# A change to a kernel

A Trainium2 kernel in raw Bass. Each change is traced through the code before it is run; then its result is given, and at the end why.

## The inputs

From the reference program:

~~~python
D_MODEL = 2048
BATCH = 1
SEQ = 512
DEPTH = 2
MIX_WIDTH = D_MODEL
EPS = 1e-6
BLOCK = 128
NEG = -1e30
SWA_WIDTH = MIX_WIDTH // 2
SWA_HEAD_DIM = 64
SWA_Q_HEADS = SWA_WIDTH // SWA_HEAD_DIM
SWA_KV_HEADS = 2
SWA_GROUP = SWA_Q_HEADS // SWA_KV_HEADS
WINDOW = 128
MLA_WIDTH = MIX_WIDTH - SWA_WIDTH
MLA_V_DIM = 128
MLA_HEADS = MLA_WIDTH // MLA_V_DIM
MLA_NOPE_DIM = 128
MLA_ROPE_DIM = 64
MLA_QK_DIM = MLA_NOPE_DIM + MLA_ROPE_DIM
Q_LORA_RANK = 384
KV_LORA_RANK = 256
ROPE_THETA = 10000.0
A_Q = SWA_Q_HEADS * SWA_HEAD_DIM
A_KV = SWA_KV_HEADS * SWA_HEAD_DIM
A_GATE = SWA_WIDTH
B_GATE = MLA_WIDTH
IN_WIDTH = A_Q + 2 * A_KV + A_GATE + Q_LORA_RANK + KV_LORA_RANK + MLA_ROPE_DIM + B_GATE
DEPTH_2 = 1
N_META = 16
SB_HEADS = 8
SB_HEAD_DIM = D_MODEL // 16
SB_WIDTH = SB_HEADS * SB_HEAD_DIM
POOL_WINDOWS = (2, 4, 8, 16)
POOL_GROUPS = len(POOL_WINDOWS)
POOL_WIDTH = D_MODEL // 2
POOL_GROUP_DIM = POOL_WIDTH // POOL_GROUPS
Q_BLOCK = 128
RMS_EPS = 1e-6
def setup_inputs(seed=0):
    out = dict(first_inputs(seed))
    for name, value in second_inputs(seed + 1).items():
        if name != "x":
            out[name + "_2"] = value
    return out
def setup_inputs(seed=0):
    import zlib
    import numpy as np
    out = dict(_drawn_inputs(seed))
    spreads = {}
    factors = {'attn_norm_g': 6.916,
     'swa_sinks': 3.745,
     'q_a_norm_g': 8.0,
     'kv_a_norm_g': 8.0,
     'meta_tokens_2': 4.388,
     'norm_gain_2': 5.622,
     'final_gain_2': 2.845}
    for name, (base, spread) in spreads.items():
        noise = np.random.default_rng([zlib.crc32(name.encode()), seed]).standard_normal(out[name].shape)
        drawn = base * np.exp(spread * noise) if base else spread * noise
        out[name] = __import__('jax').numpy.asarray(drawn.astype(out[name].dtype))
    for name, factor in factors.items():
        out[name] = (out[name] * factor).astype(out[name].dtype)
    return out
~~~

## The kernel

This version passes the check below. Parts that the changes do not touch are left out, as marked.

~~~python
from contextlib import ExitStack
import concourse.bass as bass
from concourse import mybir
import numpy as np
P = 128
D = 2048
T = 512
KT = D // P
NB = T // P
META = 16
TM = T + META
SWA_GROUPS = 4
MLA_HEADS = 8
ROPE = 64
SB_HEADS = 8
POOL_WINDOWS = (2, 4, 8, 16)
EPS = 1e-6
RAW = 2
RING = 3
MASKED = -1e30
SWA_SCALE = 64.0 ** -0.5
MLA_SCALE = 192.0 ** -0.5
SB_SCALE = 128.0 ** -0.5
C_KA, C_GA, C_CQ, C_CKV, C_KR, C_GB = 1024, 1280, 2304, 2688, 2944, 3008
C2_U, C2_GP, C2_MA, C2_MP = 4096, 5120, 6144, 8192
ALU = mybir.AluOpType
ACT = mybir.ActivationFunctionType
F32 = mybir.dt.float32
F32R = mybir.dt.float32r
AX_X = mybir.AxisListType.X
SCORE_AT = {"swa": (0, 128, 384, 640), "mla": (0, 128, 384, 768), "sb": (0, 144, 416, 816)}
PT_AT = {"swa": (0, 256, 512, 768), "mla": (0, 512, 896, 1152), "sb": (0, 512, 896, 1152)}
PT_COLS = {"swa": 896, "mla": 1280, "sb": 1280}
SB_COLS = 1344
EARLY_READS = {"mla0": range(5), "mla1": range(2), "swa": (0, 1), "sb": (0, 1, 2)}
def plan_groups():
    groups = []
    def group(kind, l, i, ktiles, outs, **more):
        groups.append({**dict(kind=kind, l=l, i=i, chunks=[ktiles[a:a + 2] for a in range(0, len(ktiles), 2)],
                              outs=outs, banks=(0, 1, 2, 3)), **more})
    full = list(range(KT))
    for l in range(2):
        group("cq", l, 0, full, ["cq0", "cq1", "cq2", "kr"])
        group("ckv", l, 0, full, ["ckv0", "ckv1", "k", "v"])
        for i in range(SWA_GROUPS):
            group("swa", l, i, full, ["q0", "q1", "g0", "g1"])
        for i in range(2):
            group("gb", l, i, full, ["g0", "g1", "g2", "g3"])
        for h in range(0, MLA_HEADS, 2):
            group("mla0", l, h // 2, [], ["qn", "qr both", "kn", "v both, half the tokens", "v, other half"],
                  banks=(0, 1, 2, 3, 0))
            group("mla1", l, h // 2, [], ["qn", "kn"], banks=(2, 3))
        for i in range(4):
            group("wo", l, i, full, ["x0", "x1", "x2", "x3"])
    for h in range(SB_HEADS):
        group("sb", 2, h, full, ["q", "k", "v", "g"])
    for i in range(4):
        group("pool", 2, i, full, ["u0", "u1", "g0", "g1"])
    for i in range(8):
        group("mix", 2, i, full, ["a0", "a1", "p0", "p1"])
        group("up", 2, i, list(range(8)), ["a0", "a1", "p0", "p1"])
    for i in range(4):
        group("wo", 2, i, full, ["x0", "x1", "x2", "x3"])
    return groups
def plan_steps():
    groups = plan_groups()
# ... lines 67 to 69 left out
    def chunk(g, what, kts):
        chunks.append((g, what, kts))
        return len(chunks) - 1
    def later(gap, *step):
        rank = {"values": 1, "hi": 2, "output": 2, "read": 3, "mla_norm": 4, "gate_log": 5, "x_rest": 6}.get(step[0], 0)
        waiting.append((slot[0] + gap, rank, number[0], step))
        number[0] += 1
    def product(n, a, m, first, last):
        kind = groups[n]["kind"]
        steps.append(("mm", n, a, m, first, last))
        if last and m in EARLY_READS.get(kind, ()):
            if kind in ("mla0", "mla1"):
                if m < 3:
                    steps.append(("hi", n, m))
                else:
                    later(5 - m, "hi", n, m)
            lag = {1: 1, 3: 3, 4: 2}.get(m) if kind == "mla0" else None
            if lag is None:
                steps.append(("read", n, m))
            else:
                later(lag, "read", n, m)
        slot[0] += 1
        for item in sorted(w for w in waiting if w[0] <= slot[0]):
            steps.append(item[3])
            waiting.remove(item)
    def head(kind, l, h, e, gaps):
        j = len(heads)
        heads.append(dict(kind=kind, l=l, h=h, e=e, j=j))
        for gap, name in gaps:
            later(gap, name, j)
# ... lines 100 to 107 left out
    for n, g in enumerate(groups):
        kind, l, i = g["kind"], g["l"], g["i"]
        if kind == "cq" or (kind == "sb" and i == 0):
            later(26 if n == 0 else 12, "sum_x", l)
        if kind in ("mla0", "mla1"):
# ... lines 113 to 122 left out
        else:
            last = len(g["chunks"]) - 1
            for c, kts in enumerate(g["chunks"]):
                a = chunk(n, kind, kts)
                for m in range(4):
                    product(n, a, m, c == 0, c == last)
                if kind in ("sb", "pool"):
                    steps.append(("meta", n, a, c))
                if kind == "gb" and i == 1 and c == 2:
                    steps.append(("fetch_latents", l, a))
                if kind == "mix" and i == 7 and c < 7:
                    steps.append(("fetch_merged", a, c))
# ... lines 135 to 140 left out
        if kind not in ("mla0", "mla1"):
# ... lines 142 to 150 left out
        if kind == "ckv":
            later(8, "norm_latent", l, 1)
            later(22, "swa_values", l)
        if kind == "swa":
            for k in range(4):
                at = 1 + 7 * k
                head("swa", l, 2 * i + k // 2, k % 2, [(at, "swa_scores"), (at + 5, "transpose"), (at + 7, "values")])
        if kind == "mla0":
            head("mla", l, 2 * i, 0, [(1, "mla_scores"), (1, "mla_norm"), (4, "transpose"), (7, "values"),
                                      (10, "output")])
# ... lines 161 to 163 left out
        if kind in ("sb", "pool"):
# ... lines 165 to 169 left out
        if kind == "pool":
            later(4, "pool", n)
        if kind in ("swa", "gb", "sb", "pool", "mix"):
            at = (4, 7, 10) if kind == "swa" else (2, 4, 6)
            for k in range(4 if kind == "gb" and i == 1 else 1):
                if kind == "gb" and i == 1:
                    at = ((4, 7, 9), (11, 13, 15), (22, 28, 30), (32, 38, 40))[k]
# ... lines 177 to 181 left out
    for at, step in enumerate(steps):
# ... lines 183 to 191 left out
def hybrid_program(nc, a, out):
    groups = plan_groups()
# ... lines 194 to 196 left out
    for gi, g in enumerate(groups):
# ... lines 198 to 204 left out
    for step in steps:
        if step[0] in ("mm", "meta"):
# ... lines 207 to 214 left out
    for c, (gi, what, kts) in enumerate(chunks):
        if what != "pool_w":
            group_done[gi] = chunk_done[c]
    def tile(kind, l, i, m):
        return tile_no[group_at[kind, l, i], m]
# ... lines 220 to 225 left out
    first_sb = next(h["j"] for h in heads if h["kind"] == "sb")
    y_count = {(h["kind"], h["l"], h["h"]): h["y0"] + 1 for h in heads}
    x_scr = [nc.dram_tensor(f"x_scr{l}", (D, T), F32, kind="Internal").ap() for l in range(2)]
    latent_scr = nc.dram_tensor("latent_scr", (2, P, 6 * 2 * T), F32, kind="Internal").ap()
    merged_scr = nc.dram_tensor("merged_scr", (KT, P, 2 * T), F32, kind="Internal").ap()
    with ExitStack() as ctx:
        def sb(name, shape, dt=F32):
            return ctx.enter_context(nc.sbuf_tensor(name, shape, dt))
        def sem(name):
            return ctx.enter_context(nc.semaphore(name))
        act_in = sb("act_in", [P, KT, 2, T], F32R)
        mixed_at = nc.sbuf_base
        mixed = sb("mixed", [P, KT, 2, T], F32R)
# ... lines 239 to 244 left out
        probs = sb("probs", [P, SB_COLS])
        probs2 = sb("probs2", [P, SB_COLS])
        buf = sb("buf", [P, 4, T])
        tmp, gate = buf[:, 0:2, :], buf[:, 2:4, :]
# ... lines 249 to 269 left out
        bank = [ctx.enter_context(nc.psum_tensor(f"bank{i}", [P, T], F32)) for i in range(4)]
        work = [ctx.enter_context(nc.psum_tensor(f"work{i}", [P, T], F32)) for i in range(3)]
        o_bank = ctx.enter_context(nc.psum_tensor("o_bank", [P, T], F32))
        G_ATTN = (0, 16)
        G_NORM2, G_FINAL1, G_FINAL2, G_BOTH = 32, 48, 64, 80
        G_LATENT = ((96, 99), (101, 104))
        G_POOL = 106
        a_flat = act_in[:, :, :, :].rearrange("p k s t -> p (k s t)")
        def latent(i):
            return act_in[:, i, :, :]
        kr_mla = act_in[:, 5, :, :]
        def qn_mla(h):
            return act_in[:, 6 + h % 2, :, :]
        def kn_mla(h):
            return act_in[:, 8 + h % 2, :, :]
        def qr_mla(pair):
            return act_in[:, 10 + pair % 2, :, :]
        def v_mla(pair):
            at = (12 + 2 * (pair % 2)) * 2 * T
            return a_flat[:, at:at + 4 * T].rearrange("p (s b c) -> p s b c", s=2, b=NB)
        def mla_dst(g, m):
            if g["kind"] == "mla1":
                return (qn_mla, kn_mla)[m](1)
            if m < 3:
                return (qn_mla(0), qr_mla(g["i"]), kn_mla(0))[m]
            return v_mla(g["i"])[:, :, 2 * (m - 3):2 * (m - 3) + 2, :].rearrange("p s b c -> p s (b c)")
        y_flat = mixed[:, 8:16, :, :].rearrange("p k s t -> p (k s t)")
        k_swa = y_flat[:, 6144:7168].rearrange("p (s t) -> p s t", s=2)
        v_swa = y_flat[:, 0:1536].rearrange("p (s b c) -> p s b c", s=2, b=NB)
        k_sb = y_flat[:, 0:2 * TM].rearrange("p (s t) -> p s t", s=2)
        q_sb = y_flat[:, 1056:2080].rearrange("p (s t) -> p s t", s=2)
# ... lines 301 to 305 left out
        def x_slot(m):
            return (probs, probs2)[m % 4 // 2][:, T * (m % 2):T * (m % 2) + T]
        def root_buf(n):
            return gate[:, 1, 0:META] if n == META else probs2[:, T:T + n]
        causal, strict = gate[:, 0, 0:P], gate[:, 0, P:2 * P]
        meta = gate[:, 0, 2 * P:2 * P + KT * META].rearrange("p (k t) -> p k t", k=KT)
        def gate_views(gi, part):
            kind = groups[gi]["kind"]
            if kind == "sb":
                return [(gate[:, 0:1, :], tmp[:, 0:1, :])]
            if kind == "gb" and groups[gi]["i"] == 1:
                return [(buf[:, part:part + 1, :], (acc, acc2, sq, r_x)[part][:, :].unsqueeze(1))]
            if kind in ("mix", "gb"):
                return [(buf[:, 2 * k:2 * k + 2, :], mix_gate(k)) for k in range(2)]
            return [(gate[:, :, :], tmp[:, :, :])]
        def mix_gate(k):
            return (probs, probs2)[k][:, 0:2 * T].rearrange("p (k t) -> p k t", k=2)
# ... lines 323 to 327 left out
        tile_ready = sem("tile_ready")
# ... lines 329 to 345 left out
        v_seq = sem("v_seq")
        s_seq = sem("s_seq")
# ... lines 348 to 358 left out
        gate_in = sem("gate_in")
# ... lines 360 to 374 left out
        def score_bank(kind, i):
            if kind == "sb":
                return (work[1][:, 0:128], work[1][:, 128:384], work[2][:, 0:384], work[1][:, :])[i]
            return (work[0][:, 0:128], work[0][:, 128:384], work[1][:, 0:384], work[2][:, :])[i]
        def turn_bank(kind, b):
            return work[((1, 2, 1) if kind == "sb" else (1, 2, 0))[b]]
        def turn_banks(kind, name):
            return {"swa": (0, 1), "mla": (0, 1, 2), "sb": (0, 1) if name == "transpose" else (2,)}[kind]
        LATENTS = 6 * 2 * T
        const_loads = [(a["ident"], ident[:, :]), (a["ones"], ones[:, :]),
                       (a["delta"], delta[:, :]), (a["cos"], cos[:, :]), (a["sin"], sin[:, :]),
                       (a["causal"], causal), (a["strict"], strict),
# ... lines 387 to 389 left out
        N_CONST = len(const_loads)
        def sq_count(k):
            return k + max(0, min(k - 2 * KT, KT))
        def x_source(l, m):
            src = a["xT"] if l == 0 else x_scr[l - 1]
            return src[m * P:(m + 1) * P, :]
        def pieces(c):
# ... lines 397 to 399 left out
            nk, k0 = len(kts), kts[0]
            def rows(w, c0, width):
                return w[k0 * P:(k0 + nk) * P, c0:c0 + width].rearrange("(k p) c -> p k c", p=P)
            if what == "q_b":
# ... lines 404 to 446 left out
        def width(c):
            what = chunks[c][1]
            if groups[chunks[c][0]]["kind"] == "mla1":
                return 128
            return {"q_b": 256, "kv_b": 384, "pool_w": 256}.get(what, 512)
        def n_k(c):
            return 2 if chunks[c][1] == "pool_w" else len(chunks[c][2])
# ... lines 454 to 458 left out
        def _(sp):
            x_reads = [0]
            def load_x(l, m):
                k = x_reads[0]
                if k >= 4:
                    sp.wait_ge(x_read, k - 3)
                if l > 0:
                    sp.wait_ge(x_saved[m % 4], 16 * (KT // 4 * (l - 1) + m // 4 + 1))
                sp.dma_start(x_slot(m), x_source(l, m)).then_inc(x_landed[m % 4], 16)
                x_reads[0] += 1
            sp.dma_start(gains[:, :], a["gains"]).then_inc(gains_in, 16)
            def load_chunk(c):
                if c >= RAW:
                    sp.wait_ge(lo_ready, c - RAW + 1)
                nk = n_k(c)
                for at, src in pieces(c):
                    dst = w_raw[:, c % RAW, 0:nk, at[0]:at[1]]
                    if len(at) == 3:
                        dst = w_raw[at[2]:at[2] + 64, c % RAW, 0:nk, at[0]:at[1]]
                    sp.dma_start(dst, src).then_inc(raw_landed[c % RAW], 16)
            for step in steps:
# ... lines 480 to 486 left out
                elif step[0] == "x_fetch":
# ... lines 488 to 491 left out
                    elif i == 0:
                        sp.wait_ge(tile_ready, tile("up", 2, 7, 3) + 1)
                    for mm in range(4):
                        load_x(l, 4 * i + mm)
                elif step[0] == "fetch_latents":
                    l, c = step[1:]
                    sp.wait_ge(mm_done, chunk_done[c])
                    sp.wait_ge(lat_saved, 16 * (l + 1))
                    sp.dma_start(a_flat[:, 0:LATENTS].bitcast(F32), latent_scr[l]).then_inc(lat_fetched, 16)
                elif step[0] == "fetch_merged":
                    c, k = step[1:]
# ... lines 503 to 513 left out
        def _(act):
            seq, asks, asked_gates = [0], [0], [0]
            def link(ins):
                ins.then_inc(s_seq, 1)
                seq[0] += 1
                act.wait_ge(s_seq, seq[0])
            def asked():
                asks[0] += 1
                act.wait_ge(to_act, asks[0])
            def root_of(n, src):
                asked()
                act.activation(root_buf(n), src[:, 0:n], ACT.Sqrt).then_inc(from_act, 1)
                nc.scalar.preload_act_table_set("natural_log_exp_and_others")
            def gates(gi, part, second):
                views = gate_views(gi, part)
                asked_gates[0] += 1
                act.wait_ge(gate_in, asked_gates[0])
                if not second:
                    for func, scale, bias in ((ACT.Abs, 1.0, 0.0), (ACT.Exp, -1.0, 0.0),
# ... lines 533 to 544 left out
            def split_hi(c):
                act.wait_ge(raw_landed[c % RAW], landed_count[c])
                if c >= RING:
                    act.wait_ge(mm_done, chunk_done[c - RING])
                nk, w = n_k(c), width(c)
                src, dst = w_raw[:, c % RAW, 0:nk, 0:w], w_hi[:, c % RING, 0:nk, 0:w]
                if chunks[c][1] == "swa":
                    src = src.rearrange("p k (x a j c) -> p (k x) a j c", x=2, a=2, j=2)
                    dst = dst.rearrange("p k (x j a c) -> p (k x) a j c", x=2, a=2, j=2)
                    act.activation(dst[:, :, 0], src[:, :, 0], ACT.Copy)
                    src, dst = src[:, :, 1], dst[:, :, 1]
                act.activation(dst, src, ACT.Copy).then_inc(hi_ready, 1)
# ... lines 557 to 581 left out
            for step in steps:
# ... lines 583 to 602 left out
                elif name == "norm_latent":
# ... lines 604 to 607 left out
                    act.wait_ge(latents_ready, l + 1)
                    act.dma_start(latent_scr[l], y_flat[:, 0:LATENTS].bitcast(F32)).then_inc(lat_saved, 16)
                elif name == "evac":
                    g = groups[step[1]]
                    kind, l, i = g["kind"], g["l"], g["i"]
                    if kind == "up" and i < 7:
                        act.wait_ge(tile_ready, tile_no[step[1], 3] + 1)
                        act.dma_start(merged_scr[2 * i:2 * i + 2].rearrange("k p t -> p k t"),
                                      merged[:, :, :, :].rearrange("p k s t -> p k (s t)").bitcast(F32)
# ... lines 617 to 660 left out
                elif name == "sb_exp":
                    asked()
                    act.activation(probs[:, :], probs[:, :], ACT.Exp).then_inc(probs_ready, 1)
                elif name in ("transpose", "transpose2"):
                    h = heads[step[1]]
# ... lines 666 to 676 left out
        def _(pool):
            for c in range(len(chunks)):
# ... lines 679 to 683 left out
                if chunks[c][1] == "swa":
# ... lines 685 to 688 left out
                    raw, hi, lo = raw[:, :, 1], hi[:, :, 1], lo[:, :, 1]
                nc.gpsimd.tensor_tensor(lo, raw, hi, ALU.subtract).then_inc(lo_ready, 1)
        @block.tensor
        def _(pe):
            sums, metas, folds = [0], [0], [0]
            def three(dst, lhs, rhs, start, stop, skip=False):
                pe.matmul(dst, lhs[0], rhs[0], start=start, stop=False, skip_group_check=skip)
                pe.matmul(dst, lhs[0], rhs[1], start=False, stop=False, skip_group_check=skip)
                return pe.matmul(dst, lhs[1], rhs[0], start=False, stop=stop, skip_group_check=skip)
            def partition_sum(src, n):
                pe.wait_ge(sum_in, sums[0] + 1)
                if sums[0] > 0:
                    pe.wait_ge(sum_read, sums[0])
                pe.matmul(work[1][:, 0:n], ones[:, :], src, start=True, stop=True).then_inc(sum_out, 1)
                sums[0] += 1
            def wait_operands(gi, m, kt):
# ... lines 705 to 710 left out
                if (kind == "cq" and l > 0) or (kind == "sb" and i == 0):
                    pe.wait_ge(tile_ready, tile("wo", l - 1, kt // 4, kt % 4) + 1)
                if kind == "mla0" and kt == 0 and i == 0:
                    pe.wait_ge(lat_fetched, 16 * (l + 1))
                if kind == "wo" and l < 2 and i == 0:
                    pe.wait_ge(y_done, y_count["swa", l, kt] if kt < 8 else y_count["mla", l, kt - 8])
                if kind == "up" and i == 0 and kt == 0:
                    pe.wait_ge(y_done, ys)
                    pe.wait_ge(pool_done, 4)
                if kind == "wo" and l == 2 and i == 0:
                    if kt < 14:
                        pe.wait_ge(merged_back[kt // 2], 16)
                    else:
                        pe.wait_ge(tile_ready, tile("up", 2, 7, 3) + 1)
            def product(gi, c, m, first, last):
                g = groups[gi]
                kind, l, i = g["kind"], g["l"], g["i"]
                what, kts = chunks[c][1:]
                if first and bank_before[gi, m] is not None:
                    pe.wait_ge(bank_free, bank_before[gi, m] + 1)
                pe.wait_ge(lo_ready, c + 1)
                hi, lo = w_hi[:, c % RING], w_lo[:, c % RING]
                for kk, kt in enumerate(kts):
                    wait_operands(gi, m, kt)
                    start, stop = first and kk == 0, last and kk == len(kts) - 1
                    if kind == "mla0" and m >= 3:
                        x = latent(3 + kt)
                        for b in range(2):
                            tokens = slice((2 * (m - 3) + b) * P, (2 * (m - 3) + b + 1) * P)
                            ins = three(bank[g["banks"][m]][:, 256 * b:256 * b + 256], (x[:, 0, tokens], x[:, 1, tokens]),
                                        (hi[:, kk, 128:384], lo[:, kk, 128:384]),
                                        start and b == 0, stop and b == 1, skip=True)
                        continue
                    if kind in ("mla0", "mla1"):
                        cols = (128, 256) if kind == "mla0" and m == 1 else (0, 128)
                        x = latent(kt if what == "q_b" else 3 + kt)
                    else:
                        cols = (128 * m, 128 * m + 128)
                        if kind == "up":
                            x = mixed[:, kt + 8 * (m // 2)]
                        elif kind == "wo" and l < 2:
                            x = mixed[:, kt]
                        else:
                            x = act_in[:, kt]
                    ins = three(bank[g["banks"][m]][:, :],
                                (hi[:, kk, cols[0]:cols[1]], lo[:, kk, cols[0]:cols[1]]),
                                (x[:, 0, :], x[:, 1, :]), start, stop)
                ins.then_inc(mm_done, 1)
# ... lines 759 to 773 left out
            def y_before(g):
                return heads[first_sb + g["i"]]["y0"] if g["kind"] == "sb" else ys
            def scores_free(h):
                if h["turn0"]:
                    pe.wait_ge(pt_lo, h["turn0"])
                pe.wait_ge(sum_read, sums[0])
            for step in steps:
# ... lines 781 to 812 left out
                elif name == "swa_values":
                    pe.wait_ge(sum_read, sums[0])
                    pe.wait_ge(tile_ready, tile("ckv", step[1], 0, 3) + 1)
                    for b in range(NB):
                        ins = pe.transpose(work[1][:, b * P:(b + 1) * P], gate[:, 0, b * P:(b + 1) * P], ident[:, :])
                    ins.then_inc(v_turned, 1)
                elif name == "swa_scores":
                    h = heads[step[1]]
                    t, e = h["h"], h["e"]
                    scores_free(h)
                    pe.wait_ge(v_ready, h["l"] + 1)
                    pe.wait_ge(tile_ready, tile("swa", h["l"], t // 2, t % 2) + 1)
                    rows = slice(64 * e, 64 * e + 64)
                    for i in range(NB):
                        k0 = max(0, (i - 1) * P)
                        w = (i + 1) * P - k0
                        dst = (work[0][:, 0:128], work[0][:, 128:384], work[1][:, 0:256], work[1][:, 256:512])[i]
                        q = mixed[rows, t, :, i * P:(i + 1) * P]
                        k = k_swa[rows, :, k0:k0 + w]
                        ins = three(dst, (q[:, 0], q[:, 1]), (k[:, 0], k[:, 1]), True, True)
                        if i % 2:
                            ins.then_inc(scored, 1)
                elif name in ("mla_scores", "sb_scores", "sb_scores2"):
# ... lines 836 to 838 left out
                    if sbk:
                        pe.wait_ge(tile_ready, tile("sb", 2, h["h"], 1) + 1)
                    elif h["h"] % 2:
                        pe.wait_ge(tile_ready, tile("mla1", h["l"], h["h"] // 2, 1) + 1)
                    else:
                        pe.wait_ge(tile_ready, tile("mla0", h["l"], h["h"] // 2, 2) + 1)
                    if sbk:
                        pe.wait_ge(v_ready, 2 + h["h"] + 1)
# ... lines 847 to 849 left out
                    for i in {"mla_scores": range(NB), "sb_scores": range(3), "sb_scores2": (3,)}[name]:
# ... lines 851 to 859 left out
                            ins = pe.matmul(dst, q[:, 1], k[:, 0], start=False, stop=True)
                        else:
                            qn, kn = qn_mla(h["h"]), kn_mla(h["h"])
                            e = ROPE * (h["h"] % 2)
                            qr, kr = qr_mla(h["h"] // 2)[e:e + ROPE], kr_mla[e:e + ROPE]
                            three(dst, (qn[:, 0, blk], qn[:, 1, blk]), (kn[:, 0, 0:w], kn[:, 1, 0:w]), True, False)
                            pe.matmul(dst[:, w - P:w], ident_r[:, :], mask, start=False, stop=False)
                            ins = three(dst, (qr[:, 0, blk], qr[:, 1, blk]), (kr[:, 0, 0:w], kr[:, 1, 0:w]),
                                        False, True)
                        if sbk and i == 1:
                            for b in range(NB):
                                qb = slice(b * P, (b + 1) * P)
# ... lines 872 to 876 left out
                elif name == "sb_values":
                    h = heads[step[1]]
                    scores_free(h)
                    pe.wait_ge(tile_ready, tile("sb", 2, h["h"], 2) + 1)
                    for b in range(NB):
                        ins = pe.transpose(work[1][:, b * P:(b + 1) * P], gate[:, 1, b * P:(b + 1) * P], ident[:, :])
# ... lines 883 to 909 left out
                elif name == "values":
                    h = heads[step[1]]
                    kind, l = h["kind"], h["l"]
                    pe.wait_ge(pt_lo, h["turn0"] + {"swa": 2, "mla": 3, "sb": 4}[kind])
                    if h["y0"] and h["e"] == 0:
                        pe.wait_ge(y_done, h["y0"])
                    if kind == "swa":
                        pe.wait_ge(v_ready, l + 1)
                    if kind == "mla":
                        pe.wait_ge(tile_ready, tile("mla0", l, h["h"] // 2, 4) + 1)
                    if kind == "sb":
                        pe.wait_ge(v_ready, 2 + h["h"] + 1)
# ... lines 922 to 950 left out
                elif name == "finish":
# ... lines 952 to 962 left out
                    pe.wait_ge(roots_ready, 1)
                    pe.matmul(work[2][:, :], ones[:, :], r_x[:, :], start=True, stop=True).then_inc(roots_spread, 1)
        @block.vector
        def _(v):
            seq, got, sums, metas, vts, gates, his = [0], [0], [0], [0], [0], [0], [0]
            def link(ins):
                ins.then_inc(v_seq, 1)
                seq[0] += 1
                v.wait_ge(v_seq, seq[0])
            def ask(ins):
                ins.then_inc(to_act, 1)
            def answer():
                got[0] += 1
                v.wait_ge(from_act, got[0])
            def split(dst, src):
                link(v.tensor_copy(dst[:, 0], src))
                return v.tensor_tensor(dst[:, 1], src, dst[:, 0].bitcast(F32), ALU.subtract)
            def inverse_root(m, n):
                root = root_buf(n)
                signal(to_act)
                answer()
                link(v.reciprocal(root, root))
                link(v.tensor_tensor(m, m, root, ALU.mult))
                link(v.tensor_tensor(m, m, root, ALU.mult))
                link(v.tensor_scalar(m, m, -0.5, 1.5, ALU.mult, ALU.add))
                link(v.tensor_tensor(m, m, root, ALU.mult))
            def read_sum(dst, width, n=T):
                v.wait_ge(sum_out, sums[0] + 1)
                v.tensor_scalar(dst, work[1][:, 0:n], 1.0 / width, EPS, ALU.mult, ALU.add).then_inc(sum_read, 1)
                sums[0] += 1
                v.wait_ge(sum_read, sums[0])
                inverse_root(dst, n)
            def full(gi, m):
                v.wait_ge(mm_done, tile_done[gi, m])
            def write_rotated(dst, swapped, c):
                link(v.tensor_tensor(swapped, swapped, sin[:, :], ALU.mult))
                link(v.tensor_tensor(c, c, swapped, ALU.add))
                link(split(dst, c))
            def gate_answer():
                gates[0] += 1
                v.wait_ge(gate_out, gates[0])
            def add_square(first, dst, k_sq):
                v.wait_ge(x_squared, k_sq + 1)
                if first:
                    v.tensor_copy(dst, sq[:, :]).then_inc(x_sq, 1)
                else:
                    v.tensor_tensor(dst, dst, sq[:, :], ALU.add).then_inc(x_sq, 1)
                v.wait_ge(x_sq, k_sq + 1)
            def lo_of_x(l, m, src, k):
                gcol = (G_ATTN[0], G_ATTN[1], G_BOTH)[l + 1] + m
                v.wait_ge(x_hi, k + 1)
                return v.scalar_tensor_tensor(act_in[:, m, 1, :], src, gains[:, gcol:gcol + 1],
                                              act_in[:, m, 0, :].bitcast(F32), ALU.mult, ALU.subtract)
# ... lines 1016 to 1049 left out
            def signal(s):
                v.sem_inc(s, 1)
            def evac(gi):
                g = groups[gi]
                kind, l, i = g["kind"], g["l"], g["i"]
                if kind == "wo":
                    evac_x(gi, g)
                    return
                def scaled(m, dst):
                    full(gi, m)
                    v.tensor_tensor(dst, bank[m][:, :], r_x[:, :], ALU.mult).then_inc(bank_free, 1)
                def bank_read(m):
                    v.wait_ge(bank_free, tile_no[gi, m] + 1)
# ... lines 1063 to 1065 left out
                if kind == "cq":
# ... lines 1067 to 1081 left out
                        ins = v.tensor_copy(swapped[p0:p0 + 32, :], kr[q0:q0 + 32, :])
                    link(ins)
                    link(v.tensor_tensor(kr, kr, cos[:, :], ALU.mult))
                    write_rotated(y_flat[:, 5 * 2 * T:6 * 2 * T].rearrange("p (s t) -> p s t", s=2),
                                  swapped, kr)
                elif kind == "ckv":
                    for m in range(2):
                        scaled(m, probs[:, T * m:T * m + T])
# ... lines 1090 to 1092 left out
                    link(v.tensor_tensor(acc2[:, :], probs[:, 0:T], probs[:, 0:T], ALU.mult))
                    link(v.tensor_tensor(sq[:, :], probs[:, T:2 * T], probs[:, T:2 * T], ALU.mult))
                    v.tensor_tensor(acc2[:, :], acc2[:, :], sq[:, :], ALU.add).then_inc(sum_in, 1)
                    link(split(k_swa, tmp[:, 0, :]))
                elif kind == "swa":
                    for m in range(2):
                        scaled(2 + m, gate[:, m, :])
                    bank_read(3)
                    signal(tile_ready)
                    signal(tile_ready)
                    signal(gate_in)
                    return
                elif kind == "gb":
                    for m in range(4):
# ... lines 1107 to 1143 left out
            def read_mla(gi, m):
# ... lines 1145 to 1148 left out
                if g["kind"] == "mla0" and m == 1:
                    c, swapped = probs2[:, 0:T], probs2[:, T:2 * T]
                    v.tensor_tensor(c, src[:, :], cos[:, :], ALU.mult).then_inc(bank_free, 1)
                    v.wait_ge(bank_free, tile_no[gi, m] + 1)
                    write_rotated(dst, swapped, c)
                else:
                    v.tensor_tensor(dst[:, 1], src[:, :], dst[:, 0].bitcast(F32), ALU.subtract).then_inc(bank_free, 1)
                    v.wait_ge(bank_free, tile_no[gi, m] + 1)
                signal(tile_ready)
            def read(gi, m):
                g = groups[gi]
                kind, i = g["kind"], g["i"]
                if kind in ("mla0", "mla1"):
                    read_mla(gi, m)
                    return
                if kind == "sb" and i == 0 and m == 0:
                    for s in range(4):
                        v.wait_ge(x_saved[s], 16 * (KT // 4) * 2)
                full(gi, m)
                dst = gate[:, 1, :] if m == 2 else tmp[:, m, :]
                v.tensor_tensor(dst, bank[m][:, :], r_x[:, :], ALU.mult).then_inc(bank_free, 1)
                v.wait_ge(bank_free, tile_no[gi, m] + 1)
                if m < 2:
                    hi_lo = mixed[:, 2 * i + m] if kind == "swa" else (q_sb, k_sb[:, :, META:TM])[m]
                    link(split(hi_lo, dst))
                signal(tile_ready)
            def read_meta(gi):
                v.wait_ge(mm_done, group_done[gi])
                if metas[0] > 0:
                    v.wait_ge(folded, metas[0])
                v.tensor_copy(meta_out[:, :], work[0][0:2 * META, 0:256]).then_inc(meta_read, 1)
                metas[0] += 1
                v.wait_ge(meta_read, metas[0])
# ... lines 1182 to 1204 left out
            for step in steps:
# ... lines 1206 to 1226 left out
                    link(v.tensor_tensor(meta_in[:, :, 1, :], work_m, meta_in[:, :, 0, :].bitcast(F32), ALU.subtract))
                elif name == "read":
                    read(*step[1:])
                elif name == "gate_min":
                    gate_answer()
                    for x, b in gate_views(*step[1:]):
                        ins = v.scalar_tensor_tensor(b, x, 0.0, b, ALU.min, ALU.subtract)
                    ins.then_inc(gate_in, 1)
                elif name == "gate_mul":
                    gate_answer()
# ... lines 1237 to 1284 left out
                elif name == "swa_values":
                    l = step[1]
                    v.wait_ge(lat_saved, 16 * (l + 1))
                    vts[0] += 1
                    v.wait_ge(v_turned, vts[0])
                    link(v.memset(v_swa[:, :, :, 64:128].bitcast(F32), 0.0))
                    src = work[1][:, :].rearrange("p (b a c) -> p b a c", b=NB, a=2)
# ... lines 1292 to 1297 left out
                elif name == "meta_kv":
# ... lines 1299 to 1301 left out
                    v.tensor_tensor(vm_sb[:, 1], o_bank[0:META, P:2 * P], vm_sb[:, 0].bitcast(F32),
                                    ALU.subtract).then_inc(fold_read, 1)
                    v.wait_ge(fold_read, metas[0])
                    signal(meta_kv_ready)
# ... lines 1306 to 1310 left out
                elif name == "swa_scores":
# ... lines 1312 to 1325 left out
                    link(v.tensor_reduce(stat[:, 0, 1:4], later3, AX_X, ALU.max))
                    ask(v.tensor_scalar(stat[:, 1, :], stat[:, 0, :], sinks8[:, l, no:no + 1], -SWA_SCALE,
                                        ALU.max, ALU.mult))
                    answer()
                    link(v.tensor_tensor(stat[:, 4, :], stat[:, 2, :], stat[:, 3, :], ALU.add))
                    link(v.reciprocal(stat[:, 5, :], stat[:, 4, :]))
                    link(v.tensor_scalar(probs[:, 0:128], probs[:, 0:128], stat[:, 5, 0:1], None, ALU.mult))
                    link(v.tensor_tensor(later3, later3, stat[:, 5, 1:4].unsqueeze(2).to_broadcast([P, 3, 256]),
# ... lines 1334 to 1360 left out
                        link(v.tensor_scalar(probs[:, at:at + P * (i + 1)], score_bank("sb", i), SB_SCALE, None, ALU.mult))
# ... lines 1362 to 1373 left out
                elif name in ("transpose", "transpose2"):
                    h = heads[step[1]]
                    kind = h["kind"]
                    for b in turn_banks(kind, name):
                        lo, hi_ = T * b, min(T * b + T, PT_COLS[kind])
                        v.wait_ge(pt_hi, h["turn0"] + b + 1)
                        v.tensor_tensor(pt[:, 1, lo:hi_], turn_bank(kind, b)[:, 0:hi_ - lo],
                                        pt[:, 0, lo:hi_].bitcast(F32), ALU.subtract).then_inc(pt_lo, 1)
                    if name == "transpose2":
                        v.wait_ge(pt_hi, h["turn0"] + 4)
                        v.tensor_tensor(ptm_sb[:, 1, :], o_bank[0:META, :], ptm_sb[:, 0, :].bitcast(F32),
                                        ALU.subtract).then_inc(pt_lo, 1)
                elif name == "output" or (name == "values" and heads[step[1]]["kind"] != "mla"):
                    h = heads[step[1]]
# ... lines 1388 to 1429 left out
def kernel(**inputs):
# ... lines 1431 to 1435 left out
    def columns(v):
        return _np.asarray(v).reshape(-1, P).T
# ... lines 1438 to 1463 left out
    a = {n: nc.dram_tensor(f"in_{n}", v.shape, _mybir.dt.from_np(v.dtype), kind="ExternalInput").ap()
         for n, v in arrays.items()}
    out = nc.dram_tensor("outT", (D, T), _mybir.dt.float32, kind="ExternalOutput").ap()
# ... lines 1467 to 1470 left out
~~~

## The check

Each version is built for the chip and then run in the instruction-level simulator with its race detector on. The run must end, and the outputs must be finite and agree with the reference within bounds. A version can fail by a data race, a semaphore race, a deadlock, NaN or inf, wrong values, a read of memory that it has not written, or a refusal by the build. The simulator fills memory that was never written with NaN and refuses most reads of bytes that still belong to an earlier tile.

## Change 1, to the kernel above

~~~diff
--- before.py
+++ after.py
@@ -32,7 +32,7 @@
 PT_AT = {"swa": (0, 256, 512, 768), "mla": (0, 512, 896, 1152), "sb": (0, 512, 896, 1152)}
 PT_COLS = {"swa": 896, "mla": 1280, "sb": 1280}
 SB_COLS = 1344
-EARLY_READS = {"mla0": range(5), "mla1": range(2), "swa": (0, 1), "sb": (0, 1, 2)}
+EARLY_READS = {"mla0": range(5), "mla1": range(2), "swa": (0,), "sb": (0, 1, 2)}
 def plan_groups():
     groups = []
     def group(kind, l, i, ktiles, outs, **more):
@@ -128,7 +128,7 @@
                     product(n, a, m, c == 0, c == last)
                 if kind in ("sb", "pool"):
                     steps.append(("meta", n, a, c))
-                if kind == "gb" and i == 1 and c == 2:
+                if kind == "gb" and i == 1 and c == 3:
                     steps.append(("fetch_latents", l, a))
                 if kind == "mix" and i == 7 and c < 7:
                     steps.append(("fetch_merged", a, c))
@@ -152,9 +152,12 @@
             later(8, "norm_latent", l, 1)
             later(22, "swa_values", l)
         if kind == "swa":
+            later(2, "q_split", n)
             for k in range(4):
-                at = 1 + 7 * k
-                head("swa", l, 2 * i + k // 2, k % 2, [(at, "swa_scores"), (at + 5, "transpose"), (at + 7, "values")])
+                at = (1, 9, 16, 23)[k]
+                turn = at + (6 if k == 0 else 5)
+                head("swa", l, 2 * i + k // 2, k % 2, [(at, "swa_scores"), (at + 2, "swa_norm"), (turn, "transpose"),
+                                                       (turn + 2, "values")])
         if kind == "mla0":
             head("mla", l, 2 * i, 0, [(1, "mla_scores"), (1, "mla_norm"), (4, "transpose"), (7, "values"),
                                       (10, "output")])
@@ -170,7 +173,7 @@
         if kind == "pool":
             later(4, "pool", n)
         if kind in ("swa", "gb", "sb", "pool", "mix"):
-            at = (4, 7, 10) if kind == "swa" else (2, 4, 6)
+            at = (5, 8, 11) if kind == "swa" else (2, 4, 6)
             for k in range(4 if kind == "gb" and i == 1 else 1):
                 if kind == "gb" and i == 1:
                     at = ((4, 7, 9), (11, 13, 15), (22, 28, 30), (32, 38, 40))[k]
@@ -226,7 +229,7 @@
     first_sb = next(h["j"] for h in heads if h["kind"] == "sb")
     y_count = {(h["kind"], h["l"], h["h"]): h["y0"] + 1 for h in heads}
     x_scr = [nc.dram_tensor(f"x_scr{l}", (D, T), F32, kind="Internal").ap() for l in range(2)]
-    latent_scr = nc.dram_tensor("latent_scr", (2, P, 6 * 2 * T), F32, kind="Internal").ap()
+    latent_scr = nc.dram_tensor("latent_scr", (2, P, 13 * T), F32, kind="Internal").ap()
     merged_scr = nc.dram_tensor("merged_scr", (KT, P, 2 * T), F32, kind="Internal").ap()
     with ExitStack() as ctx:
         def sb(name, shape, dt=F32):
@@ -277,13 +280,13 @@
         a_flat = act_in[:, :, :, :].rearrange("p k s t -> p (k s t)")
         def latent(i):
             return act_in[:, i, :, :]
-        kr_mla = act_in[:, 5, :, :]
+        kr_hi, kr_lo = act_in[:, 5, 0, :], (act_in[:, 5, 1, :], act_in[:, 6, 0, :])
         def qn_mla(h):
-            return act_in[:, 6 + h % 2, :, :]
+            return act_in[:, 7 + h % 2, :, :]
         def kn_mla(h):
-            return act_in[:, 8 + h % 2, :, :]
-        def qr_mla(pair):
-            return act_in[:, 10 + pair % 2, :, :]
+            return act_in[:, 9 + h % 2, :, :]
+        def qr_mla(e):
+            return act_in[:, 11, e, :]
         def v_mla(pair):
             at = (12 + 2 * (pair % 2)) * 2 * T
             return a_flat[:, at:at + 4 * T].rearrange("p (s b c) -> p s b c", s=2, b=NB)
@@ -291,10 +294,11 @@
             if g["kind"] == "mla1":
                 return (qn_mla, kn_mla)[m](1)
             if m < 3:
-                return (qn_mla(0), qr_mla(g["i"]), kn_mla(0))[m]
+                return (qn_mla(0), None, kn_mla(0))[m]
             return v_mla(g["i"])[:, :, 2 * (m - 3):2 * (m - 3) + 2, :].rearrange("p s b c -> p s (b c)")
         y_flat = mixed[:, 8:16, :, :].rearrange("p k s t -> p (k s t)")
-        k_swa = y_flat[:, 6144:7168].rearrange("p (s t) -> p s t", s=2)
+        kr_new = y_flat[:, 5 * 2 * T:5 * 2 * T + 3 * T].rearrange("p (n t) -> p n t", n=3)
+        k_swa = y_flat[:, 2048:4096].rearrange("p (e s t) -> p e s t", e=2, s=2)
         v_swa = y_flat[:, 0:1536].rearrange("p (s b c) -> p s b c", s=2, b=NB)
         k_sb = y_flat[:, 0:2 * TM].rearrange("p (s t) -> p s t", s=2)
         q_sb = y_flat[:, 1056:2080].rearrange("p (s t) -> p s t", s=2)
@@ -380,7 +384,7 @@
             return work[((1, 2, 1) if kind == "sb" else (1, 2, 0))[b]]
         def turn_banks(kind, name):
             return {"swa": (0, 1), "mla": (0, 1, 2), "sb": (0, 1) if name == "transpose" else (2,)}[kind]
-        LATENTS = 6 * 2 * T
+        LATENTS = 13 * T
         const_loads = [(a["ident"], ident[:, :]), (a["ones"], ones[:, :]),
                        (a["delta"], delta[:, :]), (a["cos"], cos[:, :]), (a["sin"], sin[:, :]),
                        (a["causal"], causal), (a["strict"], strict),
@@ -822,14 +826,13 @@
                     scores_free(h)
                     pe.wait_ge(v_ready, h["l"] + 1)
                     pe.wait_ge(tile_ready, tile("swa", h["l"], t // 2, t % 2) + 1)
-                    rows = slice(64 * e, 64 * e + 64)
                     for i in range(NB):
                         k0 = max(0, (i - 1) * P)
                         w = (i + 1) * P - k0
                         dst = (work[0][:, 0:128], work[0][:, 128:384], work[1][:, 0:256], work[1][:, 256:512])[i]
-                        q = mixed[rows, t, :, i * P:(i + 1) * P]
-                        k = k_swa[rows, :, k0:k0 + w]
-                        ins = three(dst, (q[:, 0], q[:, 1]), (k[:, 0], k[:, 1]), True, True)
+                        q = mixed[:, t, e, i * P:(i + 1) * P]
+                        pe.matmul(dst, q, k_swa[:, e, 0, k0:k0 + w], start=True, stop=False)
+                        ins = pe.matmul(dst, q, k_swa[:, e, 1, k0:k0 + w], start=False, stop=True)
                         if i % 2:
                             ins.then_inc(scored, 1)
                 elif name in ("mla_scores", "sb_scores", "sb_scores2"):
@@ -860,12 +863,11 @@
                             ins = pe.matmul(dst, q[:, 1], k[:, 0], start=False, stop=True)
                         else:
                             qn, kn = qn_mla(h["h"]), kn_mla(h["h"])
-                            e = ROPE * (h["h"] % 2)
-                            qr, kr = qr_mla(h["h"] // 2)[e:e + ROPE], kr_mla[e:e + ROPE]
+                            e = h["h"] % 2
                             three(dst, (qn[:, 0, blk], qn[:, 1, blk]), (kn[:, 0, 0:w], kn[:, 1, 0:w]), True, False)
                             pe.matmul(dst[:, w - P:w], ident_r[:, :], mask, start=False, stop=False)
-                            ins = three(dst, (qr[:, 0, blk], qr[:, 1, blk]), (kr[:, 0, 0:w], kr[:, 1, 0:w]),
-                                        False, True)
+                            pe.matmul(dst, qr_mla(e)[:, blk], kr_hi[:, 0:w], start=False, stop=False)
+                            ins = pe.matmul(dst, qr_mla(e)[:, blk], kr_lo[e][:, 0:w], start=False, stop=True)
                         if sbk and i == 1:
                             for b in range(NB):
                                 qb = slice(b * P, (b + 1) * P)
@@ -992,12 +994,13 @@
                 sums[0] += 1
                 v.wait_ge(sum_read, sums[0])
                 inverse_root(dst, n)
+            def head_rows(e):
+                return slice(64 * e, 64 * e + 64)
             def full(gi, m):
                 v.wait_ge(mm_done, tile_done[gi, m])
-            def write_rotated(dst, swapped, c):
+            def rotate(swapped, c):
                 link(v.tensor_tensor(swapped, swapped, sin[:, :], ALU.mult))
                 link(v.tensor_tensor(c, c, swapped, ALU.add))
-                link(split(dst, c))
             def gate_answer():
                 gates[0] += 1
                 v.wait_ge(gate_out, gates[0])
@@ -1082,8 +1085,15 @@
                         ins = v.tensor_copy(swapped[p0:p0 + 32, :], kr[q0:q0 + 32, :])
                     link(ins)
                     link(v.tensor_tensor(kr, kr, cos[:, :], ALU.mult))
-                    write_rotated(y_flat[:, 5 * 2 * T:6 * 2 * T].rearrange("p (s t) -> p s t", s=2),
-                                  swapped, kr)
+                    rotate(swapped, kr)
+                    v.memset(kr_new[ROPE:P, 1, :].bitcast(F32), 0.0)
+                    v.memset(kr_new[0:ROPE, 2, :].bitcast(F32), 0.0)
+                    link(v.tensor_copy(kr_new[:, 0, :], kr))
+                    for e in range(2):
+                        rows = slice(ROPE * e, ROPE * e + ROPE)
+                        ins = v.tensor_tensor(kr_new[rows, 1 + e, :], kr[rows, :],
+                                              kr_new[rows, 0, :].bitcast(F32), ALU.subtract)
+                    link(ins)
                 elif kind == "ckv":
                     for m in range(2):
                         scaled(m, probs[:, T * m:T * m + T])
@@ -1093,14 +1103,11 @@
                     link(v.tensor_tensor(acc2[:, :], probs[:, 0:T], probs[:, 0:T], ALU.mult))
                     link(v.tensor_tensor(sq[:, :], probs[:, T:2 * T], probs[:, T:2 * T], ALU.mult))
                     v.tensor_tensor(acc2[:, :], acc2[:, :], sq[:, :], ALU.add).then_inc(sum_in, 1)
-                    link(split(k_swa, tmp[:, 0, :]))
                 elif kind == "swa":
+                    scaled(1, tmp[:, 1, :])
                     for m in range(2):
                         scaled(2 + m, gate[:, m, :])
                     bank_read(3)
-                    signal(tile_ready)
-                    signal(tile_ready)
-                    signal(gate_in)
                     return
                 elif kind == "gb":
                     for m in range(4):
@@ -1150,7 +1157,15 @@
                     c, swapped = probs2[:, 0:T], probs2[:, T:2 * T]
                     v.tensor_tensor(c, src[:, :], cos[:, :], ALU.mult).then_inc(bank_free, 1)
                     v.wait_ge(bank_free, tile_no[gi, m] + 1)
-                    write_rotated(dst, swapped, c)
+                    rotate(swapped, c)
+                    for e in range(2):
+                        ins = v.tensor_copy(qr_mla(e)[ROPE * e:ROPE * e + ROPE, :], c[ROPE * e:ROPE * e + ROPE, :])
+                    link(ins)
+                    for e in range(2):
+                        own, other = slice(ROPE * e, ROPE * e + ROPE), slice(ROPE * (1 - e), ROPE * (1 - e) + ROPE)
+                        ins = v.tensor_tensor(qr_mla(e)[other, :], c[own, :], qr_mla(e)[own, :].bitcast(F32),
+                                              ALU.subtract)
+                    link(ins)
                 else:
                     v.tensor_tensor(dst[:, 1], src[:, :], dst[:, 0].bitcast(F32), ALU.subtract).then_inc(bank_free, 1)
                     v.wait_ge(bank_free, tile_no[gi, m] + 1)
@@ -1168,10 +1183,20 @@
                 dst = gate[:, 1, :] if m == 2 else tmp[:, m, :]
                 v.tensor_tensor(dst, bank[m][:, :], r_x[:, :], ALU.mult).then_inc(bank_free, 1)
                 v.wait_ge(bank_free, tile_no[gi, m] + 1)
-                if m < 2:
-                    hi_lo = mixed[:, 2 * i + m] if kind == "swa" else (q_sb, k_sb[:, :, META:TM])[m]
-                    link(split(hi_lo, dst))
+                if kind == "swa":
+                    query_split(gi, m)
+                elif m < 2:
+                    link(split((q_sb, k_sb[:, :, META:TM])[m], dst))
                 signal(tile_ready)
+            def query_split(gi, m):
+                q, src = mixed[:, 2 * groups[gi]["i"] + m], tmp[:, m, :]
+                for e in range(2):
+                    ins = v.tensor_copy(q[head_rows(e), e, :], src[head_rows(e), :])
+                link(ins)
+                for e in range(2):
+                    own, other = head_rows(e), head_rows(1 - e)
+                    ins = v.tensor_tensor(q[other, e, :], src[own, :], q[own, e, :].bitcast(F32), ALU.subtract)
+                link(ins)
             def read_meta(gi):
                 v.wait_ge(mm_done, group_done[gi])
                 if metas[0] > 0:
@@ -1227,6 +1252,11 @@
                     link(v.tensor_tensor(meta_in[:, :, 1, :], work_m, meta_in[:, :, 0, :].bitcast(F32), ALU.subtract))
                 elif name == "read":
                     read(*step[1:])
+                elif name == "q_split":
+                    query_split(step[1], 1)
+                    for m in range(3):
+                        signal(tile_ready)
+                    signal(gate_in)
                 elif name == "gate_min":
                     gate_answer()
                     for x, b in gate_views(*step[1:]):
@@ -1285,6 +1315,17 @@
                 elif name == "swa_values":
                     l = step[1]
                     v.wait_ge(lat_saved, 16 * (l + 1))
+                    k = tmp[:, 0, :]
+                    for e in range(2):
+                        own, other = head_rows(e), head_rows(1 - e)
+                        v.memset(k_swa[other, e, 1, :].bitcast(F32), 0.0)
+                        v.tensor_copy(k_swa[other, e, 0, :], k[own, :])
+                        ins = v.tensor_copy(k_swa[own, e, 0, :], k[own, :])
+                    link(ins)
+                    for e in range(2):
+                        own = head_rows(e)
+                        v.tensor_tensor(k_swa[own, e, 1, :], k[own, :], k_swa[own, e, 0, :].bitcast(F32),
+                                        ALU.subtract)
                     vts[0] += 1
                     v.wait_ge(v_turned, vts[0])
                     link(v.memset(v_swa[:, :, :, 64:128].bitcast(F32), 0.0))
@@ -1326,7 +1367,9 @@
                     link(v.tensor_reduce(stat[:, 0, 1:4], later3, AX_X, ALU.max))
                     ask(v.tensor_scalar(stat[:, 1, :], stat[:, 0, :], sinks8[:, l, no:no + 1], -SWA_SCALE,
                                         ALU.max, ALU.mult))
+                elif name == "swa_norm":
                     answer()
+                    later3 = probs[:, 128:896].rearrange("p (b k) -> p b k", b=3)
                     link(v.tensor_tensor(stat[:, 4, :], stat[:, 2, :], stat[:, 3, :], ALU.add))
                     link(v.reciprocal(stat[:, 5, :], stat[:, 4, :]))
                     link(v.tensor_scalar(probs[:, 0:128], probs[:, 0:128], stat[:, 5, 0:1], None, ALU.mult))
~~~

### Trace

1. The hunks, in order.
 - `EARLY_READS["swa"]` becomes `(0,)`.
 - `fetch_latents` moves from chunk 2 to chunk 3 of `gb` i=1.
 - A `q_split` step is added at +2. Swa heads run at (1, 9, 16, 23) with a separate `swa_norm`.
 - Swa gate steps move to (5, 8, 11).
 - `latent_scr` and `LATENTS` grow to 13*T.
 - `kr_mla` becomes `kr_hi` and `kr_lo`. `qn_mla`, `kn_mla` and `qr_mla` move inside `act_in`. `mla_dst` gives None for m=1.
 - `kr_new` is added. `k_swa` moves to `y_flat` columns 2048 to 4095, with shape (e, s, t).
 - Swa scores and the mla rope part use two matmuls over 128 rows.
 - `rotate` replaces `write_rotated`. The `kr` evacuation writes three planes.
 - The `ckv` evacuation drops the `k_swa` split, and `swa_values` now does it.
 - The swa evacuation scales m=1 and signals nothing. `q_split` signals `tile_ready` three times and `gate_in` once.

2. Algebra of the swa scores. `query_split` puts q_hi of head e on `q[own, e]` and q_lo on `q[other, e]`. `swa_values` puts k_hi on both halves of `k_swa[:, e, 0]`, k_lo on `k_swa[own, e, 1]` and zero on `[other, e, 1]`. The first matmul gives hi*hi + lo*hi, and the second gives hi*lo + lo*0. These are the three products of `three`, and every byte read is written.

3. Algebra of the rope part. `qr_mla(e)` holds hi on own rows and lo on the other rows. `kr_new[:, 0]` holds hi on all 128 rows, and the old code already read `kr_mla[e:e + ROPE]` for both e, so both halves carry the key. Plane 1 has lo on rows 0-63 and zero on 64-127. Plane 2 is the mirror. The sum matches, and `start=True` on the nope part covers all w columns first.

4. Layout. `kr_new` is `y_flat` 5120 to 6655, and 13*512 = 6656. In `act_in` the planes land at 5120 (tile 5, plane 0), 5632 (5, 1) and 6144 (6, 0), exactly `kr_hi`, `kr_lo[0]` and `kr_lo[1]`. Tiles 7-8 hold qn, 9-10 kn, 11 qr and 12-15 v. Nothing overlaps.

5. Does the fetch overwrite live x? It now touches tile 6. Chunk 3 of `gb` holds k-tiles 6 and 7, and SP waits for `chunk_done[c]` of that chunk, so tiles 0-7 are consumed. The DMA also waits `lat_saved`, and the first mla0 product waits `lat_fetched`. The bytes of tile 6 are free by then.

6. Does `k_swa` at 2048 to 4095 destroy latents? Those columns hold latents 2 and 3 until they are stored. `swa_values` begins with `v.wait_ge(lat_saved, 16 * (l + 1))`, before the new memsets and copies. The mla y tiles 2 and 3 share the columns later. The last swa head finishes at +30, inside `gb`, so its PE reads precede them. Closed by that wait and the step order.

7. Does k survive in `tmp[:, 0, :]` from the `ckv` evacuation until +22? The first swa group takes 32 slots and its m=0 read comes after slot 28, so that writer is later. `norm_latent` at +8 lies in between and its Vector body is left out; printed lines show `probs`, `acc2`, `sq` and the root buffer used. No printed line writes `tmp` there.

8. Order inside the new k code. The copies end in `link(ins)` before the two subtractions. Those carry no increment, but later linked Vector instructions precede `v_ready`, which PE waits for. The Trainium skill warns that a same-engine read after write needs a semaphore. The readers of k_hi have one through `link`, and k_lo is not read by Vector. The queue is strict FIFO, and `v_ready` follows further linked work.

9. Operand legality. In `tensor_tensor(q[other, e, :], src[own, :], q[own, e, :]...)` both inputs start at the same partition, and only the output differs. The same holds for `qr_mla`, and both inputs of the `k_swa` subtraction start at the same partition too. That avoids the two-quadrant hazard of the Vector page in the Trainium skill. Moving rows to other partitions by a copy already occurs in the `kr` swap.

10. Counts of `tile_ready`. Group swa had two signals from reads and two from evac. Now read(0) gives one and `q_split` gives three, again four. Tile 0 is waited for by heads k=0,1; tile 1 by k=2 at 16, after +2. `bank_free` goes m=0 (read), then 1, 2, 3 in evac, in tile order, and `bank_read(3)` completes `tmp[:, 1]` before `q_split` reads it.

11. Gates. ACT overwrites `tmp` only after `gate_in`, which `q_split` signals after its linked subtraction. One such `gate_in` per group remains, ahead of the one from `gate_min`. The step at +5 follows +2, so no cycle appears.

12. Could splitting `swa_norm` mix up `from_act` answers? `got` counts in order, so another ask between scores and norm would matter. The windows are 1-3, 9-11, 16-18 and 23-25 after a swa group. They contain `q_split` at 2 and gate steps, which use `gate_in` and `gate_out`. `norm_latent` runs at +8 of `ckv`, about 24 slots before the first window. `later3` is rebuilt, and `stat` and `probs` have no other printed writer there.

13. Swa head cadence. Transposes fall at 7, 14, 21, 28 and values at 9, 16, 23, 30. Scores of the next head share the slot of the previous values, as before. The last values at 30 precede the next evac at 32, which rewrites `gate`.
 y of tile t is counted once per pair (`y_count` is keyed by h), after both e planes were scored, so the full-height q planes are not overwritten early.

14. `qr_mla` lost its double buffer. Pair i+1 writes tile 11 in the read of mla0 m=1. Is the odd head's scores matmul of pair i finished? With pair i starting at slot 0, mla0 ends at 7, mla1 at 10, and the next m=1 read is due at slot 14 with rank 3. Even scores are at 8 and their transpose at 11. The odd head's gap is in lines 161-163, left out. With a gap up to 4, its scores come before the read, at 4 by rank 0, and Vector's own `mla_scores` step has already consumed the scores. With a gap of 5 the write would come first. The printed lines do not decide this. The lag of 1 on m=1 with rank 3 places the read behind score steps of that slot.

15. `mla_dst` returning None. The printed m=1 branch of `read_mla` no longer touches `dst`. The ACT side of `hi` is left out; `swapped` is filled outside the Vector branch, so m=1 must be treated apart there. No printed line subscripts None.

16. Weighing. Layout, algebra, counts and the two moved waits close. The riskiest new access is the single-buffered `qr_mla` write, which rests on the step order of the odd head; the `tmp[:, 0]` lifetime is second. No printed line shows a failure, so a pass is forecast, with a data race or wrong values from `qr_mla` as the main alternative.

Verdict before the run: it passes the check (chance of passing: 70 in 100).

### Result

The version passed the check. It also gave the right result on a Trainium2 chip.

## Why change 1 passed

A near version failed with a data race:

~~~text
RaceCondition: Single-core race (core 0)
WRITE(buf) without proper synchronization with prior op READ(buf) which is DVE instruction #137, but this WRITE is only synchronized with DVE instructions through #134.
Prior Instruction I-21957 : DVE TensorTensor wait:S[v_seq]>=82 out=[dt.float32r@mixed_set+1049600:[[16384, 64], [1, 512]]] in=[dt.float32@buf_set+512:[[2048, 64], [1, 512]], dt.float32@mixed_set+1024:[[16384, 64], [1, 512]]] op=AluOpType.subtract 
Current Instruction I-2020 : ACT Activation wait:S[gate_in]>=1 out=[dt.float32@buf_set:[[2048, 128], [1, 1024]]] in=[dt.float32@buf_set+1024:[[2048, 128], [1, 1024]], 0, 1, 0] func=ActivationFunctionType.Abs  update:S[s_seq]++1
~~~

From that version to this one:

~~~diff
--- before.py
+++ after.py
@@ -174,5 +174,5 @@
             later(4, "pool", n)
         if kind in ("swa", "gb", "sb", "pool", "mix"):
-            at = (4, 7, 10) if kind == "swa" else (2, 4, 6)
+            at = (5, 8, 11) if kind == "swa" else (2, 4, 6)
             for k in range(4 if kind == "gb" and i == 1 else 1):
                 if kind == "gb" and i == 1:
@@ -1109,5 +1109,4 @@
                         scaled(2 + m, gate[:, m, :])
                     bank_read(3)
-                    signal(gate_in)
                     return
                 elif kind == "gb":
@@ -1258,4 +1257,5 @@
                     for m in range(3):
                         signal(tile_ready)
+                    signal(gate_in)
                 elif name == "gate_min":
                     gate_answer()
~~~

`tmp[:, 1, :]` was the likeliest place to break. The change fills it with `scaled(1, tmp[:, 1, :])` in the evacuation, and `query_split` reads it later, at +2. ACT's gate pass then writes both planes of `tmp`, after `act.wait_ge(gate_in, asked_gates[0])`. The order holds because `signal(gate_in)` stands after `query_split(step[1], 1)`, whose last subtraction is linked. Vector waits for that result before it raises `gate_in`.

The near version raised `gate_in` in the evacuation, after `bank_read(3)`. The message names the pair. DVE #137 reads `buf_set+512`, which is `tmp[:, 1, :]`. It writes at 1049600 = 64*16384 + 1024, which is rows 64 on of tile 1, plane 0: the e = 0 subtraction of `query_split` for i = 0. The ACT `Abs` waits for `gate_in` >= 1, writes columns 0 to 1023 of `buf`, and is ordered only through #134. The two copies of `query_split` are then #135 and #136, and #134 is likely the last instruction of Vector's `swa_scores` step at +1, whose `ask` ACT has waited for.

The deciding rule comes from the code and the message: a semaphore covers only what was finished before it was raised. Moving the gate steps from 4, 7, 10 to 5, 8, 11 changes where they are issued but orders nothing between engines. In the original kernel the early read of m = 1 had finished with `tmp` before the evacuation signalled.

The trace in hindsight. Step 11 decided it: it puts the ACT overwrite of `tmp` behind the `gate_in` that `q_split` raises after its linked subtraction, which is exactly the order the near version lacked. Step 10 adds that `bank_read(3)` completes `tmp[:, 1]` before the split. Step 16 named `qr_mla` as the riskiest access, while the near version broke at `tmp`.

Among the steps resting on left-out lines: 7 (Vector body of `norm_latent`), 8 (where `v_ready` is raised), 13 (where y is written), 14 (gap of the odd mla head, and Vector's scores step) and 15 (who fills `swapped`). The pass settles for the simulator that none of these doubts, the single `qr_mla` tile included, causes a reported fault. The chip run gave the right result too.

To carry over. When a read of a shared buffer is moved into a later step, check that every semaphore that lets another engine overwrite that buffer is raised after the moved read has completed; spacing the steps further apart is not a substitute.
